# A change to a kernel

A Trainium2 kernel in raw Bass. Each change is traced through the code before it is run; then its result is given, and at the end why.

## The inputs

From the reference program:

~~~python
D_MODEL = 1024
BATCH = 1
SEQ = 256
DEPTH = 1
DEC_BATCH = 8
DEC_SEQ = 8
PAST_LEN = 1024
PAGE_SIZE = 128
GLA_HEADS = 4
GLA_DK = D_MODEL // 2 // GLA_HEADS
GLA_DV = D_MODEL // GLA_HEADS
GLA_LOWRANK = 16
GLA_GATE_NORM = 16.0
GLA_CHUNK = 16
MOBA_HEADS = 8
MOBA_HD = 64
MOBA_BLOCK = 256
MOBA_TOPK = 3
MOBA_QCHUNK = 16
ROPE_THETA = 10000.0
N_EXPERTS = 32
TOP_K = 4
D_FF = D_MODEL
SWIGLU_LIMIT = 7.0
SWIGLU_ALPHA = 1.702
MOE_BLOCK = 128
EPS = 1e-6
GLA_KW = GLA_HEADS * GLA_DK
GLA_VW = GLA_HEADS * GLA_DV
MOBA_W = MOBA_HEADS * MOBA_HD
IN_SPLITS = (GLA_KW, GLA_KW, GLA_VW, GLA_VW, GLA_LOWRANK, MOBA_W, MOBA_W, MOBA_W, D_MODEL, D_MODEL)
IN_WIDTH = 2 * GLA_KW + 2 * GLA_VW + GLA_LOWRANK + 3 * MOBA_W + 2 * D_MODEL
kernel_name = 'hybrid_gla_moba_moe_decode_step'
_drawn_inputs = setup_inputs
def setup_inputs(seed: int = 0) -> dict:
    key = jax.random.key(seed)
    ks = jax.random.split(key, 32)
    n_pages = PAST_LEN // PAGE_SIZE
    n_used = DEC_BATCH * n_pages
    n_pool = n_used + (n_used + 3) // 4
    def nrm(k, shape, scale):
        return jax.random.normal(k, shape, jnp.float32) * scale
    D = D_MODEL
    return {
        'x_prompt': nrm(ks[0], (BATCH, SEQ, D), 1.0),
        'x_sample': nrm(ks[1], (DEC_BATCH, DEC_SEQ, D), 1.0),
        'cache_k': nrm(ks[2], (DEPTH, n_pool, PAGE_SIZE, MOBA_HEADS, MOBA_HD), 1.0),
        'cache_v': nrm(ks[3], (DEPTH, n_pool, PAGE_SIZE, MOBA_HEADS, MOBA_HD), 1.0),
        'state_gla': nrm(ks[4], (DEPTH, DEC_BATCH, GLA_HEADS, GLA_DK, GLA_DV), 1.0),
        'page_table': jax.random.permutation(ks[5], n_pool)[:n_used].reshape(DEC_BATCH, n_pages).astype(jnp.int32),
        'c_prompt': nrm(ks[6], (BATCH, D), 1.0),
        'c_sample': nrm(ks[7], (DEC_BATCH, D), 1.0),
        'w_ada': nrm(ks[8], (DEPTH, D, 6 * D), D ** -0.5),
        'b_ada': nrm(ks[9], (DEPTH, 6 * D), 0.01),
        'g_norm1': 1.0 + nrm(ks[10], (DEPTH, D), 0.02),
        'w_in': nrm(ks[11], (DEPTH, D, IN_WIDTH), D ** -0.5),
        'w_gla_a2': nrm(ks[12], (DEPTH, GLA_LOWRANK, GLA_KW), GLA_LOWRANK ** -0.5),
        'b_gla_a2': nrm(ks[13], (DEPTH, GLA_KW), 0.1),
        'g_gla_head': 1.0 + nrm(ks[14], (DEPTH, GLA_DV), 0.02),
        'w_proj_gla': nrm(ks[15], (DEPTH, GLA_VW, D), GLA_VW ** -0.5),
        'w_proj_moba': nrm(ks[16], (DEPTH, MOBA_W, D), MOBA_W ** -0.5),
        'w_out': nrm(ks[17], (DEPTH, D, D), D ** -0.5),
        'g_norm2': 1.0 + nrm(ks[18], (DEPTH, D), 0.02),
        'w_router': nrm(ks[19], (DEPTH, D, N_EXPERTS), D ** -0.5),
        'b_router': nrm(ks[20], (DEPTH, N_EXPERTS), 0.01),
        'w_gate_up': nrm(ks[21], (DEPTH, N_EXPERTS, D, 2 * D_FF), D ** -0.5),
        'b_gate_up': nrm(ks[22], (DEPTH, N_EXPERTS, 2 * D_FF), 0.01),
        'w_down': nrm(ks[23], (DEPTH, N_EXPERTS, D_FF, D), D_FF ** -0.5),
        'b_down': nrm(ks[24], (DEPTH, N_EXPERTS, D), 0.01),
        'g_final': 1.0 + nrm(ks[25], (D,), 0.02),
    }
def setup_inputs(seed=0):
    import zlib
    import numpy as np
    out = dict(_drawn_inputs(seed))
    spreads = {}
    factors = {'g_norm1': 2.721,
     'g_gla_head': 3.607,
     'b_gate_up': 38.225,
     'b_down': 55.177,
     'g_final': 7.639,
     'g_norm2': 3.526,
     'b_router': 6.247}
    for name, (base, spread) in spreads.items():
        noise = np.random.default_rng([zlib.crc32(name.encode()), seed]).standard_normal(out[name].shape)
        drawn = base * np.exp(spread * noise) if base else spread * noise
        out[name] = __import__('jax').numpy.asarray(drawn.astype(out[name].dtype))
    for name, factor in factors.items():
        out[name] = (out[name] * factor).astype(out[name].dtype)
    return out
~~~

## The kernel

This version passes the check below. Parts that the changes do not touch are left out, as marked.

~~~python
from contextlib import ExitStack
import concourse.bass as bass
from concourse import mybir
F32 = mybir.dt.float32
I32 = mybir.dt.int32
U32 = mybir.dt.uint32
ACT = mybir.ActivationFunctionType
ALU = mybir.AluOpType
AX = mybir.AxisListType.X
P = 128
D = 1024
KD = D // P
NP_TOK, NB, LS = 256, 8, 8
NS_TOK = NB * LS
T = NP_TOK + NS_TOK
TILES = ((0, 128), (128, 128), (256, 64))
GH, DK, DV = 4, 128, 256
CH = 16
MH, HD = 8, 64
PAIRS = MH // 2
PAGE, NPAGES = 128, 8
BLOCK = 256
# ... lines 23 to 28 stand in the diff
BT = 64
NX = 19
NCOL = 52
FREE = 4096
LIMIT, ALPHA = 7.0, 1.702
C_GQ, C_GK, C_GV, C_GR, C_GA = 0, 512, 1024, 2048, 3072
C_MQ, C_MK, C_MV, C_BA, C_BB = 3088, 3600, 4112, 4624, 5648
# ... lines 36 to 47 stand in the diff
    _at += _n
NCST = _at
def constants():
    import numpy as np
    c = {n: np.zeros((P, w), np.float32) for n, (_, w) in CST.items()}
    r = np.arange(P)[:, None]
# ... lines 54 to 62 stand in the diff
    col = np.arange(64)[None, :]
    for b in range(NB):
        c["own"][:, 64 * b:64 * b + 64] = np.where((col // LS == b) & (col % LS <= r % LS), 0, NEG)
    half = HD // 2
    inv = (np.float32(1.0) / (np.float32(10000.0) ** (np.arange(half, dtype=np.float32) / np.float32(half)))).astype(np.float32)
    for t, (t0, n) in enumerate(TILES):
        pos = np.arange(t0, t0 + P) if t < 2 else PAGE * NPAGES + np.arange(P) % LS
        ang = (pos.astype(np.float32)[:, None] * inv[None, :]).astype(np.float32)
        c["cos"][:, half * t:half * t + half] = np.cos(ang)
        c["sin"][:, half * t:half * t + half] = np.sin(ang)
    c["before"][:] = r < q
    c["iota"][:] = np.arange(32)
    c["tri"][:] = (np.arange(4)[None, :] < np.arange(4)[:, None]).astype(np.float32).reshape(1, 16)
# ... lines 76 to 81 left out
    return np.ascontiguousarray(np.concatenate([c[n] for n in CST], axis=1))
class Steps:
    def __init__(self, engine, sem):
        self.engine, self.sem, self.fixed, self.local, self.loop, self.per = engine, sem, 0, 0, None, 0
    def link(self, ins):
        ins.then_inc(self.sem, 1)
        self.local += 1
        done = self.fixed + self.local
        self.engine.wait_ge(self.sem, done if self.loop is None else self.loop * self.per + done)
# ... lines 91 to 95 left out
def decoder_layer(nc, x_prompt, x_sample, cache_k, cache_v, state_gla, page_table, c_prompt, c_sample,
# ... lines 97 to 99 left out
    with ExitStack() as ctx:
        def sb(name, shape, dt=F32):
            return ctx.enter_context(nc.sbuf_tensor(name, shape, dt))
        def sem(name):
            return ctx.enter_context(nc.semaphore(name))
# ... lines 105 to 107 left out
        ring = sb("ring", [P, RING, SLOT])
        mem = sb("mem", [P, NMEM])
        late = ring[:, PRE:RING, :].rearrange("p a b -> p (a b)")
        def part(base, at, *dims):
            n = 1
            for d in dims:
                n *= d
            v = base[:, at:at + n]
            if len(dims) == 2:
                v = v.rearrange("p (a b) -> p a b", b=dims[1])
            if len(dims) == 3:
                v = v.rearrange("p (a b c) -> p a b c", b=dims[1], c=dims[2])
            return v
        cst = mem[:, 0:NCST]
        def const(name):
            a, n = CST[name]
            return mem[:, a:a + n]
        ident, ones = const("ident"), const("ones")
# ... lines 126 to 130 left out
        v_tok = part(mem, o + 7680, 3, D)
        x_tok = v_tok
        oTm = part(mem, o + 7680, PAIRS, T)
        h2_tok = v_tok
        gqT = part(mem, o + 10752, GH, T)
        gkT = part(mem, o + 12032, GH, T)
        oTg = part(mem, o + 10752, KD, T)
        mqT = part(mem, o + 13312, PAIRS, T)
# ... lines 139 to 148 stand in the diff
        ptp = part(mem, g0 + 1536, 2, 384)
        om_tok = part(mem, g0 + 2304, 2, MH * HD)
        kTs = part(mem, g0, PAIRS, PAGE * NPAGES)
        pex = part(mem, g0 + 4096, PAGE * NPAGES + NS_TOK)
        pts = part(mem, g0 + 5184, NPAGES, P)
        pto = part(mem, g0 + 6208, P)
        qs = part(mem, g0 + 6336, PAIRS, 32)
        osm = part(mem, g0 + 6464, P)
        e0 = g0 + 7168
# ... lines 158 to 160 left out
        wa2 = part(mem, o + 13312, GH * DK)
# ... lines 162 to 167 left out
        colB = part(mem, small + 88, 16)
        colC = part(mem, small + 104, 16)
        colD = part(mem, small + 120, 16)
        eps = part(mem, small + 136, 1)
        eqT = part(late, 0, GH, T)
        ekT = part(late, 1280, GH, T)
        e0T = part(late, 2560, GH, T)
        elT = part(late, 3840, GH, T)
        baT = part(late, 0, KD, T)
        bbT = part(late, 2560, KD, T)
        craw = part(late, 0, D)
        cexp = part(late, 1024, D)
        bT = part(late, 5120, GH, T)
        rstd = part(late, 6400, T)
        scT = part(late, 6720, KD, 32)
        mod_sb = part(late, 6976, 512)
        vraw = part(late, 6976, P)
# ... lines 185 to 190 stand in the diff
        xeT = [part(mem, m0 + 8192, KD, BT), part(mem, m0 + 8704, KD, BT)]
        glu = part(mem, m0 + 9216, 512)
        lin = part(mem, m0 + 9728, 512)
        sig = part(mem, m0 + 10240, 512)
        act_m = part(mem, m0 + 10752, 512)
# ... lines 196 to 229 left out
        ps = ctx.enter_context(nc.psum_tensor("ps", [P, 8, 512], F32))
        land = [sem(f"land{i}") for i in range(RING)]
        slot_used = sem("slot_used")
        s0_used = sem("s0_used")
        cst_in, vec_in, c_in, x_in_s, wsm_in, pt_in = (sem(n) for n in ("cst_in", "vec_in", "c_in", "x_land", "wsm_in", "pt_in"))
        dve_step, act_step, eps_sb = sem("dve_step"), sem("act_step"), sem("eps_sb")
        vecT_ps, vecT_sb, c_exp, c_silu, cT_ps, cT_sb = (sem(n) for n in ("vecT_ps", "vecT_sb", "c_exp", "c_silu", "cT_ps", "cT_sb"))
        xT_ps, xT_sb, sq_sb, ss_ps = (sem(n) for n in ("xT_ps", "xT_sb", "sq_sb", "ss_ps"))
# ... lines 238 to 246 stand in the diff
        q_sb, kt2_ps, kt2_sb, cs_ps, cs_max, cs_exp, cp_ps, cp_a, cp_d, co_ps, co_sb, cot_ps, cot_sb = (
            sem(n) for n in ("q_sb", "kt2_ps", "kt2_sb", "cs_ps", "cs_max", "cs_exp", "cp_ps", "cp_a", "cp_d",
                             "co_ps", "co_sb", "cot_ps", "cot_sb"))
        pj_ps, pj_sb, sq2_sb, ss2_ps, rt_ps, h2t_ps, h2t_sb, h2_out = (
            sem(n) for n in ("pj_ps", "pj_sb", "sq2_sb", "ss2_ps", "rt_ps", "h2t_ps", "h2t_sb", "h2_out"))
        fill_ix, fill_out, picked, rank_ps, slots_sb, g_max, g_exp, scat, slots_in, ix_done, route_done = (
            sem(n) for n in ("fill_ix", "fill_out", "picked", "rank_ps", "slots_sb", "g_max", "g_exp", "scat", "slots_in",
                             "ix_done", "route_done"))
        v_land = [sem("v_land0"), sem("v_land1")]
        x_land = [sem("xg_land0"), sem("xg_land1")]
        b_land = [sem("b_land0"), sem("b_land1")]
        y_sent = [sem("y_sent0"), sem("y_sent1")]
        ix_sb, xe_ps, xe_sb, glu_sb, sig_sb, act_sb, at_ps, at_sb, y_sb = (
            sem(n) for n in ("ix_sb", "xe_ps", "xe_sb", "glu_sb", "sig_sb", "act_sb", "at_ps", "at_sb", "y_sb"))
        dve_moe, zero_sb, moe_done, y_free, ys_sb, yt_ps, x3_sb, sq3_sb, ss3_ps, fin_sb, ft_ps, ft_sb, dve_tail = (
            sem(n) for n in ("dve_moe", "zero_sb", "moe_done", "y_free", "ys_sb", "yt_ps", "x3_sb", "sq3_sb", "ss3_ps", "fin_sb",
                             "ft_ps", "ft_sb", "dve_tail"))
        y_in = [sem(f"y_in{t}") for t in range(3)]
        turns = sem("turns")
        k_out, v_out, gs_out, y_stored = (sem(n) for n in ("k_out", "v_out", "gs_out", "y_stored"))
        N_ADA = [[0, 1, 2, 3], [7, 9, 11, 13], [15, 17, 19, 20]]
        N_GQ, N_GK, N_TM, N_GR = 4, 5, (6, 8, 10, 12, 14), (16, 18)
        N_S0, N_BA, N_CACHE, N_PROJ = 21, 23, 27, 43
# ... lines 270 to 304 left out
        def wait_item(eng, n):
            eng.wait_ge(land[n % PRE], landed[n])
# ... lines 307 to 310 left out
        def _(sp):
# ... lines 312 to 314 left out
            for vec, at, n in ((b_ada, V_BADA, 48), (g_norm1, V_G1, 8), (g_norm2, V_G2, 8), (b_gla_a2, V_BA2, 4), (g_gla_head, V_GH, 2)):
                sp.dma_start(vraw[at:at + n, :], vec[0].rearrange("(a b) -> a b", b=P)).then_inc(vec_in, 16)
# ... lines 317 to 322 left out
            sp.dma_start(b_rt, b_router.to_broadcast([P, NE])).then_inc(wsm_in, 16)
            sp.dma_start(ptab[0:1, :], page_table.rearrange("(o b) n -> o (b n)", o=1)).then_inc(pt_in, 16)
            def load(n):
                if n >= PRE:
                    sp.wait_ge(*used[n - PRE])
                if n in w2d:
                    w, c0 = w2d[n]
                    sp.dma_start(item(n), w[:, c0:c0 + 512].rearrange("(k p) n -> p k n", p=P)).then_inc(land[n % PRE], 16)
                elif n in ada_of:
                    g, q = ada_of[n]
                    sp.dma_start(ring[:, n % PRE, :].rearrange("p (k n) -> p k n", k=2),
                                 w_ada[0, 2 * P * q:2 * P * (q + 1), 2048 * g:2048 * (g + 1)].rearrange("(k p) n -> p k n", p=P)).then_inc(land[n % PRE], 16)
                elif n in (N_S0, N_S0 + 1):
                    b = 4 * (n - N_S0)
                    sp.dma_start(ring[:, n % PRE, :].rearrange("p (b n) -> p b n", n=DV),
                                 state_gla[0, b:b + 4].rearrange("b h k v -> k (b h) v")).then_inc(land[n % PRE], 16)
                else:
                    sp.dma_start(ring[:, n % PRE, :].rearrange("p (k n) -> p k n", n=D),
                                 w_proj_moba[0].rearrange("(k p) n -> p k n", p=P)).then_inc(land[n % PRE], 16)
            for n in range(N_S0 + PRE):
                load(n)
            sp.wait_ge(tm_sb, 12)
            sp.dma_start(k_prompt[0, 0].rearrange("(a p) h d -> p a (h d)", p=P), rot[:, 1, 0:2, :]).then_inc(k_out, 16)
            sp.dma_start(k_sample[0].rearrange("b l h d -> (b l) (h d)"), rot[0:64, 1, 2, :]).then_inc(k_out, 16)
# ... lines 347 to 356 stand in the diff
                sp.wait_ge(s0_used, 16 * (half + 1))
            for n in range(N_S0 + PRE, N_CACHE):
                load(n)
            sp.wait_ge(pt_in, 16)
            def key_pages(b, par):
                n = N_CACHE + 2 * par
                for j in range(NPAGES):
                    page = sp.value_load(ptab[0:1, bass.ds(b * NPAGES + j, 1)], min_val=0, max_val=cache_k.shape[1] - 1)
                    sp.dma_start(item(n)[:, j, :], k_pages[bass.ds(page, 1)].rearrange("o s n -> s (o n)")).then_inc(land[n % PRE], 16)
            for b in range(2):
                sp.wait_ge(*used[N_CACHE + 2 * b - PRE])
# ... lines 368 to 384 left out
            def expert_bias(e, par):
                sp.dma_start(bias[par][0:1, 0:2 * D], b_gate_up[0, bass.ds(e, 1), :]).then_inc(b_land[par], 16)
                sp.dma_start(bias[par][0:1, 2 * D:3 * D], b_down[0, bass.ds(e, 1), :]).then_inc(b_land[par], 16)
            for s in range(PRE):
                sp.wait_ge(*used[N_PRE - PRE + s])
                expert_slot(0, s)
            for t, (t0, n) in enumerate(TILES):
                sp.wait_ge(h2t_sb, 2 * t + 2)
                sp.dma_start(h2_rows[t0:t0 + n, :], h2_tok[0:n, t, :]).then_inc(h2_out, 16)
# ... lines 394 to 423 left out
            for t, (t0, n) in enumerate(TILES):
                sp.dma_start(ring[0:n, t, :], y_rows[t0 * 8:(t0 + n) * 8, :].rearrange("(p a) d -> p (a d)", a=8)).then_inc(y_in[t], 16)
            for t, (t0, n) in enumerate(TILES):
                sp.wait_ge(ft_sb, 2 * t + 2)
                out = y_prompt[0, t0:t0 + n, :] if t < 2 else y_sample.rearrange("b l d -> (b l) d")
                sp.dma_start(out, ring[0:n, 3 + t, 0:D]).then_inc(y_stored, 16)
# ... lines 430 to 432 left out
            sp.wait_ge(gs_out, 16)
            sp.wait_ge(s0_used, 32)
        @block.tensor
        def _(pe):
            mm = nc.tensor.matmul
            def tr(out, in_, n=P):
                return nc.tensor.transpose(out, in_, ident[0:n, 0:n])
            pe.wait_ge(cst_in, 16)
            pe.wait_ge(vec_in, 96)
            tr(ps[:, 0, 0:NVEC], vraw[0:NVEC, :], NVEC).then_inc(vecT_ps, 1)
# ... lines 443 to 457 left out
            def ada(g, q):
                if q == 0 and g:
                    pe.wait_ge(mod_done, g)
# ... lines 461 to 499 left out
            for h in range(GH):
                fm_free(9 + h)
                mm(ps[:, (9 + h) % 3, 0:T], wa2[0:16, h * DK:(h + 1) * DK], gaT[0:16, :], start=True, stop=True).then_inc(fm_ps, 1)
# ... lines 503 to 520 left out
            for j in range(8):
                which, p = divmod(j, 4)
                fm_free(21 + j)
                for t, (t0, n) in enumerate(TILES):
                    last = tr(ps[:, (21 + j) % 3, t0:t0 + n], rot[0:n, which, t, p * P:(p + 1) * P], n)
                last.then_inc(fm_ps, 1)
            ada_rows(2)
# ... lines 528 to 577 stand in the diff
            pe.wait_ge(fm_sb, 45)
            def prompt_scores(h):
                p, q0 = h // 2, HD * (h % 2)
                if h >= 2:
                    pe.wait_ge(ms_max, h - 1)
                mm(ps[:, h % 2, 0:128], mqT[q0:q0 + HD, p, 0:128], mkT[q0:q0 + HD, p, 0:128], start=True, stop=True)
                mm(ps[:, h % 2, 128:384], mqT[q0:q0 + HD, p, 128:256], mkT[q0:q0 + HD, p, 0:256], start=True, stop=True).then_inc(ms_ps, 1)
            prompt_scores(0)
            for h in range(MH):
# ... lines 587 to 600 left out
                mm(ps[:, bank, HD:2 * HD], ptp[:, h % 2, 2 * P:3 * P], mv_tok[:, 1, hs], start=False, stop=True).then_inc(mo_ps, 1)
# ... lines 602 to 610 left out
            def cache_keys(b, half, par):
                nk = N_CACHE + 2 * par
                pe.wait_ge(land[nk % PRE], half * (16 * NPAGES) + landed[nk])
# ... lines 614 to 648 left out
            def cache_out(b):
                pe.wait_ge(co_sb, b + 1)
                tr(ps[:, 7, 0:P], osm).then_inc(cot_ps, 1)
# ... lines 652 to 676 left out
            for n in range(24):
# ... lines 678 to 686 left out
                src = (oTg, oTm, hT)[which]
# ... lines 688 to 738 left out
            def down(par, n, weights):
# ... lines 740 to 746 left out
                for s in range(2):
                    pe.wait_ge(land[PRE + s], weights)
# ... lines 749 to 788 left out
        def _(act):
# ... lines 790 to 792 left out
            for k in range(KD):
                act.wait_ge(xT_ps, k + 1)
                a.copy(xT[:, k, :], ps[:, 2 + k % 3, 0:T]).then_inc(xT_sb, 1)
# ... lines 796 to 798 left out
            a.activation(rstd, ps[:, 5, 0:T], ACT.Sqrt, scale=1.0 / D, bias=eps).then_inc(rms_sb, 1)
            def shifted(shift, before):
                for k in range(KD):
                    act.wait_ge(hp_sb, before + k + 1)
                    a.activation(hT[:, k, 0:NP_TOK], hT[:, k, 0:NP_TOK], ACT.Identity, bias=modT[:, shift, k, 0:1]).then_inc(h_done, 1)
            shifted(0, 0)
            for n in range(13):
                act.wait_ge(fm_ps, n + 1)
                bank = ps[:, n % 3, 0:T]
                if n == 0:
                    a.copy(gaT[0:16, :], bank[0:16, :]).then_inc(fm_sb, 1)
                elif n < 5:
                    a.copy(gqT[:, n - 1, :], bank).then_inc(fm_sb, 1)
                elif n < 9:
                    a.copy(gkT[:, n - 5, :], bank).then_inc(fm_sb, 1)
                else:
                    h = n - 9
                    a.activation(elT[:, h, :], bank, ACT.Identity, bias=vT[:, V_BA2 + h:V_BA2 + h + 1]).then_inc(fm_sb, 1)
            act.wait_ge(gla_d, 1)
            a.activation(eqT, eqT, ACT.Exp).then_inc(act_step, 1)
            act.wait_ge(act_step, 1)
            a.activation(eqT, eqT, ACT.Ln, bias=1.0).then_inc(gla_a, 1)
            act.wait_ge(gla_d, 3)
            a.activation(ekT, eqT, ACT.Exp, scale=-1.0 / GATE_NORM).then_inc(act_step, 1)
            act.wait_ge(act_step, 2)
            a.activation(eqT, eqT, ACT.Exp, scale=1.0 / GATE_NORM).then_inc(act_step, 1)
            a.activation(e0T, bT, ACT.Exp, scale=1.0 / GATE_NORM).then_inc(gla_a, 1)
            act.wait_ge(gla_d, 4)
            a.activation(elT, elT, ACT.Exp, scale=1.0 / GATE_NORM).then_inc(gla_a, 1)
            for n in range(13, 21):
                act.wait_ge(fm_ps, n + 1)
                a.activation(grT[:, n - 13, :], ps[:, n % 3, 0:T], ACT.Sigmoid).then_inc(fm_sb, 1)
            for n in range(21, 29):
# ... lines 832 to 841 stand in the diff
                    a.activation(tmp[0:n, 0:DV], ps[0:n, 5 + u % 2, 0:DV], ACT.Square, accum_out=colA[0:n, 0:1]).then_inc(act_step, 1)
                    act.wait_ge(act_step, 4 + u)
                    a.activation(colC[0:n, 0:1], colA[0:n, 0:1], ACT.Sqrt, scale=1.0 / DV, bias=eps[0:n]).then_inc(o_sq, 1)
            for n in range(29, 45):
# ... lines 846 to 848 left out
            for h in range(MH):
# ... lines 850 to 862 left out
                a.copy(ptp[:, h % 2, :], ps[:, 3 + h % 2, 0:384]).then_inc(mt_sb, 1)
            act.wait_ge(mot_ps, 1)
            for f in range(2):
                a.copy(oTm[:, 2 * f:2 * f + 2, 0:NP_TOK], ps[:, 3 + f, :].rearrange("p (a b) -> p a b", b=NP_TOK)).then_inc(mot_sb, 1)
            def cache_keys(b):
                for jj in range(8):
                    act.wait_ge(kt2_ps, b * 8 + jj + 1)
                    f = jj % 2
                    a.copy(kTs[:, jj // 2, 512 * f:512 * f + 512], ps[:, jj % 4, :]).then_inc(kt2_sb, 1)
            def cache_exp(b):
                act.wait_ge(cs_max, b + 1)
                for j in range(NBLK + 1):
                    c0, c1 = (BLOCK * j, BLOCK * (j + 1)) if j < NBLK else (PAGE * NPAGES, PAGE * NPAGES + NS_TOK)
                    src = ps[:, 4 + j // 2, (j % 2) * BLOCK:(j % 2 + 1) * BLOCK] if j < NBLK else tmp[:, 0:NS_TOK]
# ... lines 877 to 880 left out
                a.copy(pto[0:NS_TOK, :], ps[0:NS_TOK, 2, 0:P]).then_inc(cp_a, 1)
# ... lines 882 to 887 left out
            a.activation(rstd, ps[:, 4, 0:T], ACT.Sqrt, scale=1.0 / D, bias=eps).then_inc(rms_sb, 1)
            shifted(3, KD)
            for j in range(6):
# ... lines 891 to 893 left out
                a.copy(h2_tok[0:n, t, 512 * f:512 * f + 512], ps[0:n, j % 4, :]).then_inc(h2t_sb, 1)
# ... lines 895 to 898 left out
            def expert(par, n):
                act.wait_ge(xe_ps, n + 1)
                a.copy(xeT[par], ps[:, par, :].rearrange("p (k n) -> p k n", n=BT)).then_inc(xe_sb, 1)
# ... lines 902 to 904 left out
                a.copy(actT, ps[:, 6, :].rearrange("p (c f n) -> p c f n", c=4, f=2)).then_inc(at_sb, 1)
# ... lines 906 to 916 left out
            a.activation(rstd_tail, ps[:, 6, 0:T], ACT.Sqrt, scale=1.0 / D, bias=eps).then_inc(rms_sb, 1)
            for j in range(6):
# ... lines 919 to 921 left out
                a.copy(ring[0:n, 3 + t, 512 * f:512 * f + 512], ps[0:n, j, :]).then_inc(ft_sb, 1)
        @block.vector
        def _(dve):
# ... lines 925 to 927 left out
            v.memset(eps, EPS).then_inc(eps_sb, 1)
# ... lines 929 to 944 left out
            def modulation(g):
# ... lines 946 to 949 left out
                for j in range(4):
                    src = ps[:, 7, :].rearrange("p (c r) -> p c r", c=4)[:, :, 32 * j:32 * j + 9]
                    add = vT[:, V_BADA + 16 * g + 4 * j:V_BADA + 16 * g + 4 * j + 4, None].to_broadcast([P, 4, 9])
                    last = v.tensor_tensor(modT[:, 2 * g + j // 2, 4 * (j % 2):4 * (j % 2) + 4, :], src, add, ALU.add)
                last.then_inc(mod_done, 1)
            def modulated(shift, gain, scale):
# ... lines 956 to 960 left out
                v.tensor_tensor(hs, hs, modT[:, shift, :, 1:9, None].to_broadcast([P, KD, NB, LS]), ALU.add).then_inc(hs_done, 1)
                for k in range(KD):
                    v.scalar_tensor_tensor(hT[:, k, 0:NP_TOK], xT[:, k, 0:NP_TOK], s1[:, k, 0:1], rstd[:, 0:NP_TOK], ALU.mult, ALU.mult).then_inc(hp_sb, 1)
            modulation(0)
            dve.wait_ge(mod_done, 1)
            modulated(0, V_G1, 1)
            def chunks(x, which):
                if which == 0:
                    return x[:, :, 0:NP_TOK].rearrange("p h (c l) -> p h c l", l=CH)
                return x[:, :, NP_TOK:T].rearrange("p h (c l) -> p h c l", l=LS)
            def against(out, at):
                for w, ln in ((0, CH), (1, LS)):
                    b = chunks(bT, w)
# ... lines 974 to 979 stand in the diff
                    v.scalar_tensor_tensor(eqT, elT, -1.0, elT, ALU.mult, ALU.min).then_inc(gla_d, 1)
                if step == 1:
                    dve.wait_ge(gla_a, 1)
                    link(v.scalar_tensor_tensor(elT, elT, 0.0, eqT, ALU.min, ALU.subtract))
                    for h in range(GH):
                        last = v.tensor_tensor_scan(bT[:, h, :], const("scan"), elT[:, h, :], 0.0, ALU.mult, ALU.add)
                    last.then_inc(gla_d, 1)
                if step == 2:
                    dve.wait_ge(gla_d, 2)
                    for dst, x, y in against(eqT, lambda ln: ln // 2 - 1):
                        last = v.tensor_tensor(dst, x, y, ALU.subtract)
                    link(last)
                    v.tensor_scalar(eqT, eqT, CLAMP, -CLAMP, ALU.min, ALU.max).then_inc(gla_d, 1)
                if step == 3:
                    for dst, x, y in against(elT, lambda ln: ln - 1):
                        last = v.tensor_tensor(dst, y, x, ALU.subtract)
                    last.then_inc(gla_d, 1)
                if step == 4:
                    dve.wait_ge(gla_a, 2)
                    v.tensor_copy(edec[:, :, 0:16], chunks(e0T, 0)[:, :, :, CH - 1])
                    link(v.tensor_copy(edec[:, :, 16:24], chunks(e0T, 1)[:, :, :, LS - 1]))
                    v.scalar_tensor_tensor(eqT, gqT, DK ** -0.5, eqT, ALU.mult, ALU.mult)
                    v.tensor_tensor(ekT, gkT, ekT, ALU.mult)
# ... lines 1003 to 1009 stand in the diff
                dve.wait_ge(tm_ps, n + 1)
                bank = ps[0:rows, 3 + t, :]
                if c < 2:
                    v.tensor_copy(v_tok[0:rows, t, 512 * c:512 * c + 512], bank).then_inc(tm_sb, 1)
                elif c < 4:
                    x = bank.rearrange("p (h a d) -> p h a d", a=2, d=HD // 2)
                    r = rot[0:rows, c - 2, t, :].rearrange("p (h a d) -> p h a d", a=2, d=HD // 2)
                    cos = const("cos")[0:rows, None, 32 * t:32 * t + 32].to_broadcast([rows, MH, 32])
                    sin = const("sin")[0:rows, None, 32 * t:32 * t + 32].to_broadcast([rows, MH, 32])
                    s = tmp[0:rows, 0:256].rearrange("p (h d) -> p h d", d=32)
                    v.tensor_tensor(r[:, :, 0, :], x[:, :, 0, :], cos, ALU.mult)
                    v.tensor_tensor(r[:, :, 1, :], x[:, :, 1, :], cos, ALU.mult)
                    link(v.tensor_tensor(s, x[:, :, 1, :], sin, ALU.mult))
                    link(v.tensor_tensor(r[:, :, 0, :], r[:, :, 0, :], s, ALU.subtract))
                    link(v.tensor_tensor(s, x[:, :, 0, :], sin, ALU.mult))
                    v.tensor_tensor(r[:, :, 1, :], r[:, :, 1, :], s, ALU.add).then_inc(tm_sb, 1)
# ... lines 1026 to 1032 stand in the diff
            for m in range(8):
                dve.wait_ge(fm_sb, 14 + m)
                v.tensor_tensor(grT[:, m, :], ps[:, (13 + m) % 3, 0:T], grT[:, m, :], ALU.mult).then_inc(gr_sb, 1)
# ... lines 1036 to 1075 stand in the diff
                        src = ps[:, 2 if f else 7, 0:4 * n].rearrange("p (h j n) -> p j h n", j=2, n=n)[:, j]
                        gr = grT[:, 4 * f:4 * f + 4, t0:t0 + n].rearrange("p (h j) n -> p j h n", j=2)[:, j]
# ... lines 1078 to 1083 stand in the diff
                link(v.reciprocal(colD[:, 2 * (h % 2):2 * (h % 2) + 2], colC[:, 2 * (h % 2):2 * (h % 2) + 2]))
                for t in range(2):
                    last = v.tensor_scalar(om_tok[:, t, h * HD:(h + 1) * HD], ps[:, 5 + h % 2, t * HD:(t + 1) * HD],
                                           colD[:, 2 * (h % 2) + t:2 * (h % 2) + t + 1], None, ALU.mult)
                last.then_inc(mo_sb, 1)
            for h in range(MH):
# ... lines 1090 to 1093 left out
                link(v.tensor_tensor(x, ps[:, h % 2, 0:384], const("causal"), ALU.add))
                v.tensor_reduce(colA[:, 0:1], x[:, 0:P], AX, ALU.max)
                link(v.tensor_reduce(colA[:, 1:2], x[:, P:3 * P], AX, ALU.max))
                v.tensor_scalar(colB[:, 2 * (h % 2):2 * (h % 2) + 2], colA[:, 0:2], -HD ** -0.5, None, ALU.mult).then_inc(ms_max, 1)
# ... lines 1098 to 1107 left out
            def cache_max(b):
# ... lines 1109 to 1115 left out
                mine = gsum4[:, :, None].to_broadcast([P, 4, 4])
                other = gsum4[:, None, :].to_broadcast([P, 4, 4])
# ... lines 1118 to 1129 left out
                v.tensor_scalar(colB[:, 0:4], colA[:, 8:12], colB[:, 4:5], None, ALU.add).then_inc(cs_max, 1)
# ... lines 1131 to 1139 left out
            def cache_out(b):
                dve.wait_ge(cot_ps, b + 1)
                for hh in range(2):
                    rows = slice(64 * hh, 64 * hh + 64)
                    src = ps[rows, 7, 0:P].rearrange("p (a r) -> p a r", r=32)[:, :, 8 * hh:8 * hh + 8]
# ... lines 1145 to 1164 left out
            for n in range(24):
# ... lines 1166 to 1170 left out
                elif which == 1:
                    link(v.tensor_tensor(bbT[:, m, :], bank, bbT[:, m, :], ALU.mult))
                    v.tensor_tensor(hT[:, m, :], baT[:, m, :], bbT[:, m, :], ALU.add).then_inc(pj_sb, 1)
                else:
# ... lines 1175 to 1178 left out
                    v.tensor_tensor(xT[:, m, NP_TOK:T], xT[:, m, NP_TOK:T], tmp[:, 0:NS_TOK], ALU.add).then_inc(pj_sb, 1)
# ... lines 1180 to 1249 left out
            v.tensor_scalar(row_ix[:], slots[:], 2.0, const("half"), ALU.mult, ALU.add).then_inc(ix_done, 1)
            def expert(par, n):
                dve.wait_ge(slot_used, n * RING + PRE)
# ... lines 1253 to 1256 left out
                v.scalar_tensor_tensor(lin, lin, 1.0, glu, ALU.add, ALU.mult).then_inc(dve_moe, 1)
# ... lines 1258 to 1275 left out
            for t, (t0, n) in enumerate(TILES):
# ... lines 1277 to 1285 left out
                v.scalar_tensor_tensor(acc, y[:, TOPK - 1, :], gates[0:n, t, TOPK - 1:TOPK], acc, ALU.mult, ALU.add).then_inc(ys_sb, 1)
            for t, (t0, n) in enumerate(TILES):
                dve.wait_ge(yt_ps, t + 1)
                for m in range(KD):
                    src = ps[:, 2 * t + m // 4, (m % 4) * n:(m % 4 + 1) * n]
# ... lines 1291 to 1304 left out
        def _(pool):
# ... lines 1306 to 1317 left out
            for b in range(2):
                pool.wait_ge(*used[N_CACHE + 2 * b + 1 - PRE])
# ... lines 1320 to 1395 left out
~~~

## The check

Each version is built for the chip and then run in the instruction-level simulator with its race detector on. The run must end, and the outputs must be finite and agree with the reference within bounds. A version can fail by a data race, a semaphore race, a deadlock, NaN or inf, wrong values, a read of memory that it has not written, or a refusal by the build. The simulator fills memory that was never written with NaN and refuses most reads of bytes that still belong to an earlier tile. The race detector takes semaphore waits and drains, with what follows from them, as order. Queue order serves between TensorE's matmuls and transposes, except in the row-tile case below; on another engine it does not order a compute instruction's write after an earlier compute instruction's read, whatever the distance. It also counts as data races, when nothing orders them, two engines on one PSUM bank and 32-partition quadrant, reads included; two matmuls from different row tiles of one tiling mode into one bank and quadrant; and two Pool instructions in which different Q7 cores both read or both write the same 16 partitions, the cores being counted from each operand's start partition. A wait on an engine's compute instruction covers its earlier compute instructions. Most reads of SBUF or PSUM bytes last written under another tensor's name are refused, padding included.

## Change 1, to the kernel above

~~~diff
--- before.py
+++ after.py
@@ -23,6 +23,7 @@
 NBLK = PAGE * NPAGES // BLOCK
 NEG = -1e30
 GATE_NORM = 16.0
+LEVELS = (16, 32, 64)
 CLAMP = 38.0 * GATE_NORM
 EPS = 1e-6
 NE, TOPK = 32, 4
@@ -36,12 +37,12 @@
 SLOT = 4096
 RING = 6
 PRE = 4
-NMEM = 27800
+NMEM = 28184
 V_BADA, V_G1, V_G2, V_GF, V_BA2, V_GH = 0, 48, 56, 64, 72, 76
 NVEC = 78
 CST = {}
 _at = 0
-for _name, _n in (("ident", 128), ("ones", 128), ("gla_p", 128), ("gla_s", 64), ("rows_p", 8), ("rows_s", 8),
+for _name, _n in (("ident", 128), ("ones", 128), ("gla_p", 512), ("gla_s", 64), ("rows_s", 8),
                   ("causal", 384), ("own", 512), ("cos", 96), ("sin", 96), ("before", 128), ("iota", 32),
                   ("tri", 16), ("scan", 320), ("row0", 64), ("half", 1)):
     CST[_name] = (_at, _n)
@@ -54,9 +55,10 @@
     q = np.arange(P)[None, :]
     c["ident"][:] = r == q
     c["ones"][:] = 1
-    c["gla_p"][:] = (r <= q) & (r // CH == q // CH)
+    c["gla_p"][:, 0:P] = (r <= q) & (r // CH == q // CH)
+    for j, w in enumerate(LEVELS):
+        c["gla_p"][:, P * (j + 1):P * (j + 2)] = (r // (2 * w) == q // (2 * w)) & (r // w % 2 == 0) & (q // w % 2 == 1)
     c["gla_s"][:64] = ((r <= q) & (r // LS == q // LS))[:64, :64]
-    c["rows_p"][:] = r // CH == np.arange(8)
     c["rows_s"][:64] = (r // LS == np.arange(8))[:64]
     c["causal"][:, 0:128] = np.where(q <= r, 0, NEG)
     c["causal"][:, 256:384] = np.where(q <= r, 0, NEG)
@@ -139,10 +141,14 @@
         mkT = part(mem, o + 14592, PAIRS, T)
         mv_tok = part(mem, o + 15872, 3, MH * HD)
         g0 = o + 17408
-        state = part(mem, g0, 2, GH, DV)
-        km = part(mem, g0 + 2048, 2, 8, DK)
-        qm = part(mem, g0 + 4096, 2, 8, P)
-        o_tok = part(mem, g0 + 6144, D)
+        state = part(mem, g0, GH, DV)
+        o_tok = part(mem, g0 + 1024, D)
+        q32, k32, q64, k64 = (part(mem, g0 + 3072 + 1024 * j, GH, NP_TOK) for j in range(4))
+        q128 = part(mem, g0 + 2048, GH, NP_TOK)
+        k128 = part(late, 5120, GH, NP_TOK)
+        k_tok = part(late, 6144, 2, GH * DK)
+        km = part(mem, g0 + 3072, 2, 8, DK)
+        qm = part(late, 5120, 2, 8, NS_TOK)
         rot = part(mem, g0, 2, 3, MH * HD)
         pin = part(mem, g0, 2, 384)
         pexp = part(mem, g0 + 768, 2, 384)
@@ -185,6 +191,9 @@
         att = part(late, 7488, 2, P)
         edec = part(late, 7744, GH, 24)
         tmp = part(late, 7840, 320)
+        e32 = part(late, 8096, GH, 8)
+        e64 = part(late, 8128, GH, 4)
+        e128 = part(late, 8144, GH, 2)
         m0 = o + 10752
         bias = [part(mem, m0, 3072), part(mem, m0 + 3072, 3072)]
         x_in = [part(mem, m0 + 6144, D), part(mem, m0 + 7168, D)]
@@ -238,9 +247,9 @@
         ada_ps, mod_rows, modT_ps, mod_done = (sem(n) for n in ("ada_ps", "mod_rows", "modT_ps", "mod_done"))
         hp_sb, h_done, hs_done, rms_sb = sem("hp_sb"), sem("h_done"), sem("hs_done"), sem("rms_sb")
         fm_ps, fm_sb, gr_sb, tm_ps, tm_sb = (sem(n) for n in ("fm_ps", "fm_sb", "gr_sb", "tm_ps", "tm_sb"))
-        gla_d, gla_a = sem("gla_d"), sem("gla_a")
-        kt_ps, km_sb, qm_sb, att_ps, att_sb, d_ps, s_new, o_part, o_ps = (
-            sem(n) for n in ("kt_ps", "km_sb", "qm_sb", "att_ps", "att_sb", "d_ps", "s_new", "o_part", "o_ps"))
+        gla_d, gla_a, q128_sb = sem("gla_d"), sem("gla_a"), sem("q128_sb")
+        kt_ps, kt_sb, km_sb, qm_sb, att_ps, att_sb, d_ps, s_new, o_part, o_ps = (
+            sem(n) for n in ("kt_ps", "kt_sb", "km_sb", "qm_sb", "att_ps", "att_sb", "d_ps", "s_new", "o_part", "o_ps"))
         o_sq, o_norm, ot_ps, ot_sb = (sem(n) for n in ("o_sq", "o_norm", "ot_ps", "ot_sb"))
         ms_ps, ms_max, ms_exp, mt_ps, mt_sb, mo_ps, mo_sb, mot_ps, mot_sb = (
             sem(n) for n in ("ms_ps", "ms_max", "ms_exp", "mt_ps", "mt_sb", "mo_ps", "mo_sb", "mot_ps", "mot_sb"))
@@ -347,10 +356,10 @@
             sp.wait_ge(tm_sb, 15)
             sp.dma_start(v_prompt[0, 0].rearrange("(a p) h d -> p a (h d)", p=P), mv_tok[:, 0:2, :]).then_inc(v_out, 16)
             sp.dma_start(v_sample[0].rearrange("b l h d -> (b l) (h d)"), mv_tok[0:64, 2, :]).then_inc(v_out, 16)
-            sp.wait_ge(s_new, 8 * GH * 2)
-            sp.dma_start(gla_prompt[0, 0].rearrange("h k v -> k h v"), state[:, 0]).then_inc(gs_out, 16)
+            sp.wait_ge(s_new, 2 * GH)
+            sp.dma_start(gla_prompt[0, 0].rearrange("h k v -> k h v"), state).then_inc(gs_out, 16)
             for half in range(2):
-                sp.wait_ge(s_new, 8 * GH * 3)
+                sp.wait_ge(s_new, 2 * GH + 8 * GH)
                 n = N_S0 + half
                 sp.dma_start(gla_sample[0, 4 * half:4 * half + 4].rearrange("b h k v -> k (b h) v"),
                              ring[:, n % PRE, :].rearrange("p (b n) -> p b n", n=DV)).then_inc(s0_used, 16)
@@ -528,50 +537,77 @@
             pe.wait_ge(fm_sb, 29)
             pe.wait_ge(gla_d, 5)
             pe.wait_ge(tm_sb, 15)
-            for t, (t0, n) in enumerate(TILES):
+            pe.wait_ge(mod_done, 3)
+            for t, (t0, n) in enumerate(TILES):
+                for h in range(GH):
+                    last = tr(ps[0:n, (2, 7, 3)[t], h * DK:(h + 1) * DK], (elT if t == 2 else k128)[:, h, t0:t0 + n])
+            last.then_inc(kt_ps, 1)
+            def att_scores(u):
+                t, h = divmod(u, GH)
+                cols = slice(t * P, (t + 1) * P)
+                if u:
+                    pe.wait_ge(att_sb, u)
+                for j, (kk, qq) in enumerate(((ekT, eqT), (elT, e0T), (k32, q32), (k64, q64))):
+                    last = mm(ps[:, 4, j * P:(j + 1) * P], kk[:, h, cols], qq[:, h, cols], start=True, stop=True)
+                last.then_inc(att_ps, 1)
+            def o_and_delta(u):
+                t, h = divmod(u, GH)
+                values = v_tok[:, t, h * DV:(h + 1) * DV]
+                pe.wait_ge(att_sb, u + 1)
+                if u >= 2:
+                    pe.wait_ge(o_norm, u - 1)
                 if t:
-                    pe.wait_ge(km_sb, GH * t)
-                for h in range(GH):
-                    last = tr(ps[0:n, 3, h * DK:(h + 1) * DK], elT[:, h, t0:t0 + n])
-                last.then_inc(kt_ps, 1)
-                for h in range(GH):
-                    u = GH * t + h
-                    if u:
-                        pe.wait_ge(att_sb, u)
-                    mm(ps[0:n, 4, 0:n], ekT[:, h, t0:t0 + n], eqT[:, h, t0:t0 + n], start=True, stop=True).then_inc(att_ps, 1)
-                    pe.wait_ge(att_sb, u + 1)
-                    pe.wait_ge(km_sb, u + 1)
-                    pe.wait_ge(qm_sb, u + 1)
-                    if u >= 2:
-                        pe.wait_ge(o_norm, u - 1)
-                    values = v_tok[0:n, t, h * DV:(h + 1) * DV]
-                    mm(ps[0:n, 5 + u % 2, 0:DV], att[0:n, u % 2, 0:n], values, start=True, stop=False)
-                    def delta(c):
-                        if 8 * u + c >= 2:
-                            pe.wait_ge(s_new, 8 * u + c - 1)
-                        mm(ps[:, c % 2, 0:DV], km[0:n, u % 2, c, :], values, start=True, stop=True).then_inc(d_ps, 1)
-                    if t == 2 and h == 0:
-                        wait_item(pe, N_S0)
-                        wait_item(pe, N_S0 + 1)
-                    delta(0)
-                    delta(1)
-                    for c in range(8):
-                        if t < 2:
-                            if c:
-                                pe.wait_ge(s_new, 8 * u + c)
-                            prior = state[:, c % 2, h, :]
-                        else:
-                            prior = ring[:, (N_S0 + c // 4) % PRE, ((c % 4) * GH + h) * DV:((c % 4) * GH + h + 1) * DV]
-                        mm(ps[0:n, 5 + u % 2, 0:DV], qm[:, u % 2, c, 0:n], prior, start=False, stop=c == 7).then_inc(o_part, 1)
-                        if c < 6:
-                            delta(c + 2)
+                    pe.wait_ge(s_new, h + 1)
+                    pe.wait_ge(q128_sb, 1)
+                    mm(ps[:, 5 + u % 2, 0:DV], q128[:, h, P:2 * P], state[:, h, :], start=True, stop=False)
+                mm(ps[:, 5 + u % 2, 0:DV], att[:, u % 2, :], values, start=t == 0, stop=True).then_inc(o_part, 1)
+                pe.wait_ge(kt_sb, 1)
+                if u >= 2:
+                    pe.wait_ge(s_new, u - 1)
+                mm(ps[:, u % 2, 0:DV], k_tok[:, t, h * DK:(h + 1) * DK], values, start=True, stop=True).then_inc(d_ps, 1)
+            def o_transposes(t):
+                n = TILES[t][1]
                 pe.wait_ge(o_norm, GH * (t + 1))
                 if t:
                     pe.wait_ge(ot_sb, t)
                 for m in range(KD):
                     last = tr(ps[:, 7 if m < 4 else 2, (m % 4) * n:(m % 4 + 1) * n], o_tok[0:n, m * P:(m + 1) * P], n)
                 last.then_inc(ot_ps, 1)
-            pe.wait_ge(s_new, 96)
+            att_scores(0)
+            for u in range(2 * GH):
+                if u + 1 < 2 * GH:
+                    att_scores(u + 1)
+                o_and_delta(u)
+                if u == GH:
+                    o_transposes(0)
+            n, s0 = NS_TOK, slice(NP_TOK, T)
+            for h in range(GH):
+                u = 2 * GH + h
+                x0 = 2 * GH + 8 * h
+                pe.wait_ge(att_sb, u)
+                mm(ps[0:n, 4, 0:n], ekT[:, h, s0], eqT[:, h, s0], start=True, stop=True).then_inc(att_ps, 1)
+                if h == 0:
+                    o_transposes(1)
+                    wait_item(pe, N_S0)
+                    wait_item(pe, N_S0 + 1)
+                pe.wait_ge(att_sb, u + 1)
+                pe.wait_ge(km_sb, h + 1)
+                pe.wait_ge(qm_sb, h + 1)
+                pe.wait_ge(o_norm, u - 1)
+                values = v_tok[0:n, 2, h * DV:(h + 1) * DV]
+                mm(ps[0:n, 5 + u % 2, 0:DV], att[0:n, u % 2, 0:n], values, start=True, stop=False)
+                def delta(c):
+                    pe.wait_ge(s_new, x0 + c - 1)
+                    mm(ps[:, c % 2, 0:DV], km[0:n, h % 2, c, :], values, start=True, stop=True).then_inc(d_ps, 1)
+                delta(0)
+                delta(1)
+                for c in range(8):
+                    prior = ring[:, (N_S0 + c // 4) % PRE, ((c % 4) * GH + h) * DV:((c % 4) * GH + h + 1) * DV]
+                    mm(ps[0:n, 5 + u % 2, 0:DV], qm[:, h % 2, c, :], prior, start=False, stop=c == 7).then_inc(o_part, 1)
+                    if c < 6:
+                        delta(c + 2)
+            o_transposes(2)
+            pe.wait_ge(s_new, 10 * GH)
             pe.wait_ge(ot_sb, 3)
             for it in range(4):
                 fm_item(29 + 4 * it, N_BA + it)
@@ -832,10 +868,13 @@
                 act.wait_ge(fm_ps, n + 1)
                 which, p = divmod(n - 21, 4)
                 a.copy((mqT, mkT)[which][:, p, :], ps[:, n % 3, 0:T]).then_inc(fm_sb, 1)
+            act.wait_ge(kt_ps, 1)
+            a.copy(k_tok[:, 0, :], ps[:, 2, :])
+            a.copy(k_tok[:, 1, :], ps[:, 7, :]).then_inc(kt_sb, 1)
             for t, (t0, n) in enumerate(TILES):
                 for h in range(GH):
                     u = GH * t + h
-                    act.wait_ge(o_part, 8 * u + 8)
+                    act.wait_ge(o_part, u + 1 if t < 2 else 2 * GH + 8 * h + 8)
                     if u:
                         act.wait_ge(o_sq, u)
                         act.wait_ge(o_norm, u)
@@ -974,6 +1013,16 @@
                     ref = b[:, :, :, at(ln):at(ln) + 1]
                     for h in range(GH):
                         yield chunks(out, w)[:, h], b[:, h], ref[:, h].to_broadcast([P, b.shape[2], ln])
+            def level(w, q, k, e, q2, k2):
+                for src, dst, mine, other in ((q, q2, 1, 0), (k, k2, 0, 1)):
+                    if dst is None:
+                        continue
+                    for h in range(GH):
+                        x, y = (z[:, h, 0:NP_TOK].rearrange("p (c a l) -> p a c l", a=2, l=w) for z in (src, dst))
+                        d = e[:, h, 0:NP_TOK // w].rearrange("p (c a) -> p a c", a=2)[:, other, :, None].to_broadcast([P, NP_TOK // w // 2, w])
+                        v.tensor_tensor(y[:, mine], x[:, mine], d, ALU.mult)
+                        last = v.tensor_copy(y[:, other], x[:, other])
+                return last
             def decay(step):
                 if step == 0:
                     dve.wait_ge(fm_sb, 13)
@@ -1003,7 +1052,16 @@
                 if step == 5:
                     v.scalar_tensor_tensor(e0T, gqT, DK ** -0.5, e0T, ALU.mult, ALU.mult)
                     dve.wait_ge(gla_a, 3)
-                    v.tensor_tensor(elT, gkT, elT, ALU.mult).then_inc(gla_d, 1)
+                    link(v.tensor_tensor(elT, gkT, elT, ALU.mult))
+                if step == 6:
+                    link(level(16, e0T, elT, edec, q32, k32))
+                    link(v.tensor_tensor(e32, edec[:, :, 0:16:2], edec[:, :, 1:16:2], ALU.mult))
+                if step == 7:
+                    link(level(32, q32, k32, e32, q64, k64))
+                    link(v.tensor_tensor(e64, e32[:, :, 0:8:2], e32[:, :, 1:8:2], ALU.mult))
+                if step == 8:
+                    link(level(64, q64, k64, e64, None, k128))
+                    v.tensor_tensor(e128, e64[:, :, 0:4:2], e64[:, :, 1:4:2], ALU.mult).then_inc(gla_d, 1)
             for n in range(15):
                 c, t = divmod(n, 3)
                 rows = TILES[t][1]
@@ -1026,7 +1084,7 @@
                     dve.wait_ge(tm_sb, n + 1)
                 else:
                     v.tensor_copy(mv_tok[0:rows, t, :], bank).then_inc(tm_sb, 1)
-                if 6 <= n < 12:
+                if n >= 6:
                     decay(n - 6)
                 if n == 11:
                     modulation(1)
@@ -1036,40 +1094,32 @@
             modulation(2)
             dve.wait_ge(fm_sb, 29)
             dve.wait_ge(k_out, 32)
-            link(v.memset(mem[:, g0:g0 + 6144], 0.0))
-            for t, (t0, n) in enumerate(TILES):
-                ln = CH if t < 2 else LS
-                for h in range(GH):
-                    u = GH * t + h
-                    if u >= 2:
-                        dve.wait_ge(o_part, 8 * (u - 1))
-                    if t == 2 and h < 2:
-                        link(v.memset(qm[:, u % 2], 0.0))
-                    at = g0 + 4096 + 1024 * (u % 2)
-                    diag = mem[:, at:at + 8 * (P + ln)].rearrange("p (c x) -> p c x", x=P + ln)[:, :, 0:ln]
-                    v.tensor_copy(diag, e0T[:, h, t0:t0 + n].rearrange("p (c l) -> p c l", l=ln)).then_inc(qm_sb, 1)
-                    dve.wait_ge(att_ps, u + 1)
-                    v.tensor_tensor(att[0:n, u % 2, 0:n], ps[0:n, 4, 0:n], const("gla_p" if t < 2 else "gla_s")[0:n, 0:n], ALU.mult).then_inc(att_sb, 1)
-                    dve.wait_ge(kt_ps, t + 1)
-                    v.tensor_tensor(km[0:n, u % 2], ps[0:n, 3, None, h * DK:(h + 1) * DK].to_broadcast([n, 8, DK]),
-                                    const("rows_p" if t < 2 else "rows_s")[0:n, :, None].to_broadcast([n, 8, DK]), ALU.mult).then_inc(km_sb, 1)
-                    for c in range(8):
-                        dve.wait_ge(d_ps, 8 * u + c + 1)
-                        dec = edec[:, h, 8 * t + c:8 * t + c + 1]
-                        if t < 2:
-                            if u or c:
-                                dve.wait_ge(s_new, 8 * u + c)
-                                dve.wait_ge(o_part, 8 * u + c)
-                            old, new = state[:, c % 2, h, :], state[:, (c + 1) % 2, h, :]
-                        else:
-                            dve.wait_ge(o_part, 8 * u + c + 1)
-                            old = new = ring[:, (N_S0 + c // 4) % PRE, ((c % 4) * GH + h) * DV:((c % 4) * GH + h + 1) * DV]
-                        v.scalar_tensor_tensor(new, old, dec, ps[:, c % 2, 0:DV], ALU.mult, ALU.add).then_inc(s_new, 1)
-                    dve.wait_ge(o_sq, u + 1)
-                    link(v.reciprocal(colB[0:n, 0:1], colC[0:n, 0:1]))
-                    if t and h == 0:
-                        dve.wait_ge(ot_ps, t)
-                    v.tensor_scalar(o_tok[0:n, h * DV:(h + 1) * DV], ps[0:n, 5 + u % 2, 0:DV], colB[0:n, 0:1], None, ALU.mult).then_inc(o_norm, 1)
+            level(64, q64, None, e64, q128, None).then_inc(q128_sb, 1)
+            def masked(u):
+                dve.wait_ge(att_ps, u + 1)
+                four = ps[:, 4, :]
+                link(v.tensor_tensor(four, four, const("gla_p"), ALU.mult))
+                if u >= 2:
+                    dve.wait_ge(o_part, u - 1)
+                v.tensor_reduce(att[:, u % 2, :], four.rearrange("p (j n) -> p n j", j=4), AX, ALU.add).then_inc(att_sb, 1)
+            def new_state(u):
+                t, h = divmod(u, GH)
+                dve.wait_ge(d_ps, u + 1)
+                if t == 0:
+                    v.tensor_copy(state[:, h, :], ps[:, u % 2, 0:DV]).then_inc(s_new, 1)
+                else:
+                    dve.wait_ge(o_part, u + 1)
+                    v.scalar_tensor_tensor(state[:, h, :], state[:, h, :], e128[:, h, t:t + 1], ps[:, u % 2, 0:DV], ALU.mult, ALU.add).then_inc(s_new, 1)
+            def normed(u):
+                t, h = divmod(u, GH)
+                n = TILES[t][1]
+                dve.wait_ge(o_sq, u + 1)
+                link(v.reciprocal(colB[0:n, 0:1], colC[0:n, 0:1]))
+                if t and h == 0:
+                    dve.wait_ge(ot_ps, t)
+                v.tensor_scalar(o_tok[0:n, h * DV:(h + 1) * DV], ps[0:n, 5 + u % 2, 0:DV], colB[0:n, 0:1], None, ALU.mult).then_inc(o_norm, 1)
+            def gated(t):
+                t0, n = TILES[t]
                 dve.wait_ge(ot_ps, t + 1)
                 for f in range(2):
                     for j in range(2):
@@ -1078,6 +1128,47 @@
                         to = oTg[:, 4 * f:4 * f + 4, t0:t0 + n].rearrange("p (h j) n -> p j h n", j=2)[:, j]
                         last = v.scalar_tensor_tensor(to, src, vT[:, V_GH + j:V_GH + j + 1], gr, ALU.mult, ALU.mult)
                 last.then_inc(ot_sb, 1)
+            masked(0)
+            dve.wait_ge(kt_ps, 1)
+            link(v.memset(qm, 0.0))
+            for u in range(2 * GH):
+                if u + 1 < 2 * GH:
+                    masked(u + 1)
+                new_state(u)
+                normed(u)
+                if u == GH:
+                    gated(0)
+            def sample_masks(h):
+                if h >= 2:
+                    dve.wait_ge(o_part, 2 * GH + 8 * (h - 1))
+                else:
+                    dve.wait_ge(att_ps, 2 * GH)
+                at = 5120 + 8 * NS_TOK * (h % 2)
+                diag = late[:, at:at + 8 * NS_TOK].rearrange("p (c x) -> p c x", x=NS_TOK)
+                for c in range(8):
+                    last = v.tensor_copy(diag[:, c, LS * c:LS * c + LS], e0T[:, h, NP_TOK + LS * c:NP_TOK + LS * c + LS])
+                last.then_inc(qm_sb, 1)
+                v.tensor_tensor(km[0:NS_TOK, h % 2], ps[0:NS_TOK, 3, None, h * DK:(h + 1) * DK].to_broadcast([NS_TOK, 8, DK]),
+                                const("rows_s")[0:NS_TOK, :, None].to_broadcast([NS_TOK, 8, DK]), ALU.mult).then_inc(km_sb, 1)
+            n = NS_TOK
+            for h in range(GH):
+                u = 2 * GH + h
+                x0 = 2 * GH + 8 * h
+                if h < 2:
+                    sample_masks(h)
+                dve.wait_ge(att_ps, u + 1)
+                v.tensor_tensor(att[0:n, u % 2, 0:n], ps[0:n, 4, 0:n], const("gla_s")[0:n, 0:n], ALU.mult).then_inc(att_sb, 1)
+                if h == 0:
+                    gated(1)
+                for c in range(8):
+                    dve.wait_ge(d_ps, x0 + c + 1)
+                    dve.wait_ge(o_part, x0 + c + 1)
+                    s0 = ring[:, (N_S0 + c // 4) % PRE, ((c % 4) * GH + h) * DV:((c % 4) * GH + h + 1) * DV]
+                    v.scalar_tensor_tensor(s0, s0, edec[:, h, 16 + c:17 + c], ps[:, c % 2, 0:DV], ALU.mult, ALU.add).then_inc(s_new, 1)
+                if h + 2 < GH:
+                    sample_masks(h + 2)
+                normed(u)
+            gated(2)
             dve.wait_ge(gs_out, 16)
             def prompt_out(h):
                 dve.wait_ge(mo_ps, h + 1)
~~~

### Trace

1. Hunks in order.
 - `LEVELS` is new. `NMEM` goes 27800→28184, `gla_p` 128→512, and `rows_p` (8) is dropped. `gla_p` becomes four masks.
 - Layout: one `state`; new `q32,k32,q64,k64,q128` in `mem`; `k128,k_tok,qm` in `late`; `km` over `q32,k32`; `e32,e64,e128` in `late` 8096..8152.
 - Semaphores `kt_sb` and `q128_sb` are added.
 - SP waits on `s_new` become 8 and 40.
 - PE: one transpose group, then pipelined prompt units, then sample units.
 - ACT: `k_tok` copies and new `o_part` counts.
 - DVE: `level`, decay steps 6 to 8, `masked`, `new_state`, `normed`, `gated`, `sample_masks`.

2. Space. Constants grow by 384−8 = 376 words, under the 384 added. `mem` takes 112736 B and `ring` 98304 B, together 211040 B. The Trainium skill's SBUF page gives about 208 KiB usable, leaving about 1,800 B. The other tensors' declarations are left out, so the total cannot be formed. The growth is 1536 B.

3. Aliases in `late`. `bT` is 5120..6400, `rstd` ..6720, `scT` ..6976, `mod_sb` ..7488, `att` ..7744, `edec` ..7840, `tmp` 7840..8160. Does `e32` at 8096 meet `tmp`? The rotation uses `tmp[0:rows, 0:256]`, ending at 8096, and ACT's Square also uses 256 columns. The scalars are first written at n=12, after the last rotation (n=11). Closed for the printed uses.

4. `k128` (5120..6144) overwrites `bT` in step 8. ACT's read of `bT` precedes `gla_a` 2, awaited in step 4. DVE's step-3 reads precede `gla_d` 4, then ACT's `gla_a` 3, awaited in step 5. Closed.

5. `k_tok` (6144..7168) covers the `bT` tail, `rstd`, `scT` and part of `mod_sb`. ACT writes it after `kt_ps` 1, which PE issues after `pe.wait_ge(mod_done, 3)`, hence after all modulation work. The earlier readers precede that. Closed.

6. Decay. `elT` is now linked, and that covers `e0T`. At w=16, c=8: x is [P,2,8,16] and d is [P,8,16]. Odd-chunk queries are multiplied by the even chunk's decay, and even-chunk keys by the odd chunk's. Then `e32` has 8 entries, `e64` 4 and `e128` 2. Each level and product is linked before the next. `last` is always bound: with `dst is None` the other half sets it. `gla_d` is 4 after step 3 and 5 at `e128`, matching `pe.wait_ge(gla_d, 5)`. At w=64, c=2, and tile 1 columns 128..255 of `q128` hold decay from token 128.

7. The q/k tables start at g0+3072, exactly the end of `rot` (2·3·512 = 3072). `q128` at g0+2048 lies over `rot`, but is written after `fm_sb` 29 (PE's reads) and `k_out` 32 (DMA's reads). Whether a left-out name lives in g0+3072..7168 during n=12..14 is not printed.

8. Masks. Block 0 is the same 16-chunk with r≤q, paired with `ekT,eqT`. Block 1 pairs `elT,e0T` for even to odd 16-chunks within 32. Blocks 2 and 3 pair `k32,q32` and `k64,q64`. Together they cover every r≤q in 128 once. Four matmuls with start=True share bank 4: each clears the bank's bits but not its data (PSUM page), and none accumulates across, so the results stand.

9. `masked`: in-place multiply in PSUM, fp32, one PSUM input and one SBUF input; legal. It is linked, then the reduce over j reads [P,128,4]. The `att` slot is reused after `o_part` u−1, the completion of unit u−2. PE rewrites bank 4 only after `att_sb` u.

10. Transposes. Tiles 0, 1, 2 go to banks 2, 7, 3. Bank 2's old readers are covered by `fm_sb` 29 and, for the `grT` reads, `mod_done` 3; bank 7 by `mod_done` 3; bank 3 by `tm_sb` 15. ACT copies banks 2 and 7, with `kt_sb` on the second; PE waits for it in `o_and_delta(0)`, before `o_transposes(0)` writes those banks. Bank 3 keeps the sample keys, since no printed GLA write touches it.

11. Prompt loop by hand. u=0: PE issues scores 0, waits `att_sb` 1, issues scores 1, output 0 (bank 5) and delta 0 (bank 0). DVE does masked 0, masked 1, state 0, normed 0. u=2: PE needs `o_norm` 1 and `s_new` 1, both supplied. u=4: PE needs `s_new` 1 and `q128_sb` 1, uses start=True on `q128` then start=False on `att`. DVE waits `o_part` 5 before overwriting the state. `normed(4)` waits `ot_ps` 1; PE issues `o_transposes(0)` right after `o_and_delta(4)`, needing only `o_norm` 4. u=7: `s_new`, `d_ps`, `o_part` and `o_norm` end at 8. No cycle.

12. `colB` is rewritten in `normed(u+1)` after the read in `normed(u)`. `o_sq` u+2 comes from ACT, which waited `o_norm` u+1. Ordered.

13. Sample start. The `qm` memset over `k128` follows `kt_ps` 1. `km` over `q32,k32` follows `att_ps` 8, the last prompt scores. `qm`'s zeros lie off the diagonal and every h writes the same diagonal places. Delta 0 of h=0 waits `s_new` 7 (bank 0, unit 6) and delta 1 waits 8. DVE waits `d_ps` 9 and `o_part` 9. At c=7 of h=3 these reach 40, matching SP and `10 * GH`.

14. The order of `sample_masks` is 0, 2, 1, 3: mask 2 runs at the end of h=0, before mask 1 at the start of h=1. So `km_sb` 2 is met by mask 2 while PE's h=1 wants mask 1. Can PE read `km[1]` early? PE first waits `att_sb` 10, whose DVE instruction comes after `sample_masks(1)`, and a wait covers earlier ones of the engine. For h=2, mask 2 is earlier than `att_sb` 11; for h=3, mask 3 is earlier than `att_sb` 12. Closed.

15. Reuse at mask 2: `o_part` 16 is h=0's last output matmul, and delta 7 was issued before it on PE, so slot 0 of both `km` and `qm` is free. Mask 3 waits 24 likewise.

16. `o_transposes(1)` comes after the h=0 sample scores and needs `o_norm` 8 and `ot_sb` 1. DVE's `gated(1)` runs after `att_sb` 9. `normed(8)` waits `ot_ps` 2, already issued. `o_transposes(2)` needs `o_norm` 12 and `ot_sb` 2. ACT's sample counts 16, 24, 32, 40 match. No cycle.

17. Outputs. SP stores `state` after `s_new` 8; no later GLA write touches it, and DVE waits `gs_out` 16 before `pin`. Later writes over `e0T` and `elT` follow `ot_sb` 3 and `s_new` 40. The zero memset is not needed: tile 0 creates the state by copy, and each table is fully written.

18. Weighing. The riskiest access is PE's h=1 read of `km[1]`/`qm[1]` under the permuted mask order, closed by `pe.wait_ge(att_sb, u + 1)`. What stays open is the unseen remainder of SBUF (about 1,800 B) and unseen names in g0+3072..7168. Nothing printed fails, so the forecast is a pass.

Verdict before the run: it passes the check (chance of passing: 84 in 100).

### Result

The version passed the check.

## Why change 1 passed

A near version deadlocked:

~~~text
DeadlockException: Deadlock detected!
simulate(): machine quiescent with 14 timeline(s) still parked — deadlock:
  The program has branches, so an instruction said to be still to come may never run.
  Core 0: PE is stuck at I-1508 (EventSemaphore, just before kernel.py:448): gla_d (Sem140) is 5 and must be >= 6. Everything found on this core that adds to it has run; DVE I-3837 (TensorTensor, kernel.py:1064) is the last in program order.
  Core 0: DVE is stuck at I-3875 (TensorTensor, kernel.py:1102): att_ps (Sem147) is 0 and must be >= 1. PE I-1524 (Matmult, kernel.py:551) would add 1, but comes 16 instructions after I-1508, where PE is stuck; 11 more instructions would add to it.
[cut]
~~~

From that version to this one:

~~~diff
--- before.py
+++ after.py
@@ -536,5 +536,5 @@
             ada_rows(2)
             pe.wait_ge(fm_sb, 29)
-            pe.wait_ge(gla_d, 6)
+            pe.wait_ge(gla_d, 5)
             pe.wait_ge(tm_sb, 15)
             pe.wait_ge(mod_done, 3)
@@ -1023,5 +1023,5 @@
                         v.tensor_tensor(y[:, mine], x[:, mine], d, ALU.mult)
                         last = v.tensor_copy(y[:, other], x[:, other])
-                link(last)
+                return last
             def decay(step):
                 if step == 0:
@@ -1055,11 +1055,11 @@
                     link(v.tensor_tensor(elT, gkT, elT, ALU.mult))
                 if step == 6:
-                    level(16, e0T, elT, edec, q32, k32)
+                    link(level(16, e0T, elT, edec, q32, k32))
                     link(v.tensor_tensor(e32, edec[:, :, 0:16:2], edec[:, :, 1:16:2], ALU.mult))
                 if step == 7:
-                    level(32, q32, k32, e32, q64, k64)
+                    link(level(32, q32, k32, e32, q64, k64))
                     link(v.tensor_tensor(e64, e32[:, :, 0:8:2], e32[:, :, 1:8:2], ALU.mult))
                 if step == 8:
-                    level(64, q64, k64, e64, None, k128)
+                    link(level(64, q64, k64, e64, None, k128))
                     v.tensor_tensor(e128, e64[:, :, 0:4:2], e64[:, :, 1:4:2], ALU.mult).then_inc(gla_d, 1)
             for n in range(15):
@@ -1095,6 +1095,5 @@
             dve.wait_ge(fm_sb, 29)
             dve.wait_ge(k_out, 32)
-            level(64, q64, None, e64, q128, None)
-            v.memset(eps, EPS).then_inc(q128_sb, 1)
+            level(64, q64, None, e64, q128, None).then_inc(q128_sb, 1)
             def masked(u):
                 dve.wait_ge(att_ps, u + 1)
~~~

PE's start depends on a count that the change could easily have broken. It takes `.then_inc(gla_d, 1)` off the `elT` product in decay step 5 and puts one on the `e128` product in step 8. The increments are then steps 0, 1, 2, 3 and 8: five in all, so `pe.wait_ge(gla_d, 5)` is met by the last table. Because that increment comes after every linked `level` call, the same wait also covers `k128`, `q32`, `k32`, `q64` and `k64` before PE reads them.

The near version had `pe.wait_ge(gla_d, 6)`. Its message says `gla_d` is 5, must be at least 6, and everything found that adds to it has run, DVE I-3837 being the last. DVE is then stuck in `masked(0)` on `att_ps` 0, whose matmul I-1524 comes 16 instructions after the stuck I-1508. The other differing lines only move the `link` call out of `level` and put `q128_sb` on the last copy instead of a `memset` of `eps`; none adds to `gla_d`.

The deciding rule comes from the code and the message: a wait may not ask for more increments than its semaphore receives. The pipelined sections also count out: `s_new`, `d_ps` and `o_part` reach 8 after the prompt and 40 after the samples. The permuted sample masks are held by the wait `att_sb` at `u + 1`.

The trace in hindsight. The forecast was right. Step 6 decided it: it counted `gla_d` as 4 after step 3 and 5 at `e128`, matching the wait, which is exactly where the near version failed. Steps 11, 13, 14 and 16 closed the remaining counts and the mask order 0, 2, 1, 3. Step 2 could not form the full SBUF total because other declarations are left out, and step 7 left open an unseen name in g0+3072..7168 during n=12..14. The pass settles both for the build and the simulator; nothing was run on a chip.

To carry over. When a change moves a semaphore increment to the end of a longer chain of steps, recount every increment against the consumer's wait, and check that the last one comes after all the buffers the consumer reads.
